# A change to a kernel

A Trainium2 kernel in raw Bass. Each change is traced through the code before it is run; then its result is given, and at the end why.

## The inputs

From the reference program:

~~~python
D_MODEL = 1024
BATCH = 1
SEQ = 512
DEPTH = 1
MEM_LEN = 256
HEAD_DIM = 64
CHUNK = 128
A_GROUPS = 4
A_WIDTH = D_MODEL // 2
A_GROUP_W = A_WIDTH // A_GROUPS
SWA_HEADS = 4
SWA_KV_HEADS = 2
SWA_WIDTH = SWA_HEADS * HEAD_DIM
SWA_KV_WIDTH = SWA_KV_HEADS * HEAD_DIM
WINDOW = 128
MEM_HEADS = 4
MEM_WIDTH = MEM_HEADS * HEAD_DIM
MIX_WIDTH = A_WIDTH + SWA_WIDTH + MEM_WIDTH
IN_WIDTH = 2 * A_WIDTH + SWA_WIDTH + 2 * SWA_KV_WIDTH + MEM_WIDTH + MIX_WIDTH
N_BUCKETS = 32
MAX_DISTANCE = 128
EPS = 1e-6
NEG = -1e30
CHUNK_2 = 64
Q_BLOCK = 128
N_HEADS = 16
N_KV_HEADS = 4
ROPE_DIM = HEAD_DIM // 4
ROPE_THETA = 500000.0
IDX_HEADS = 8
IDX_DIM = 64
TOPK_MAX = 256
SSD_D_INNER = 2 * D_MODEL
SSD_HEAD_DIM = 64
SSD_HEADS = SSD_D_INNER // SSD_HEAD_DIM
SSD_GROUPS = 4
SSD_STATE = 128
SSD_CONV = 4
SSD_XBC = SSD_D_INNER + 2 * SSD_GROUPS * SSD_STATE
N_EXPERT_GROUPS = 4
EXPERTS_PER_GROUP = 8
EXPERT_TOPK = 2
EXPERT_HIDDEN = 256
Q_W = N_HEADS * HEAD_DIM
IN_PROJ_W = sum(SPLITS)
def setup_inputs(seed=0):
    out = dict(first_inputs(seed))
    for name, value in second_inputs(seed + 1).items():
        if name != "x":
            out[name + "_2"] = value
    return out
def setup_inputs(seed=0):
    import zlib
    import numpy as np
    out = dict(_drawn_inputs(seed))
    spreads = {}
    factors = {'mem_norm_g': 4.134,
     'v_norm_b': 4.674,
     'attn_sinks': 4.891,
     'attn_norm_2': 2.69,
     'q_norm_2': 8.0,
     'k_norm_2': 7.108,
     'idx_k_norm_2': 5.445,
     'conv_b_2': 2.752,
     'ssd_norm_2': 3.827,
     'ffn_norm_2': 2.819,
     'b_route_group_2': 4.547,
     'b_route_expert_2': 5.974,
     'd_skip_2': 2.997}
    for name, (base, spread) in spreads.items():
        noise = np.random.default_rng([zlib.crc32(name.encode()), seed]).standard_normal(out[name].shape)
        drawn = base * np.exp(spread * noise) if base else spread * noise
        out[name] = __import__('jax').numpy.asarray(drawn.astype(out[name].dtype))
    for name, factor in factors.items():
        out[name] = (out[name] * factor).astype(out[name].dtype)
    return out
~~~

## The kernel

This version passes the check below. Parts that the changes do not touch are left out, as marked.

~~~python
from contextlib import ExitStack
import numpy as np
import concourse.bass as bass
from concourse import mybir
F32 = mybir.dt.float32
F32R = mybir.dt.float32r
ALU = mybir.AluOpType
ACT = mybir.ActivationFunctionType
AX = mybir.AxisListType
P = 128
S = 512
D = 1024
TT = S // P
KC = D // P
# ... lines 15 to 24 left out
N_EXP = 32
HID = 256
CAP = P // 2
PAIRS = N_EXP // 2
# ... lines 29 to 34 stand in the diff
N_ROWS_A, N_ROWS_B = 72, 96
BANKS = 4
ALL = (0, 1, 2, 3)
class Turns:
# ... lines 39 to 41 left out
    def take(self, banks=None):
        s = self.k % 2
        self.k += 1
        if banks is None:
# ... lines 46 to 64 left out
def pair_of(step):
    return PAIRS + (step // 3 - 1) % OVER_PAIRS if step % 3 == 2 else 2 * (step // 3) + step % 3
# ... lines 67 to 88 left out
def bc(ap, axis, n):
    a = ap.unsqueeze(axis)
    shape = list(a.shape)
    shape[axis] = n
    return a.broadcast_to(shape)
# ... lines 94 to 97 left out
def program(nc, d, out):
    w1, w2 = d["w_in"][0], d["w_in_2"][0]
    x1_dram = nc.dram_tensor("x1_scratch", [S, D], F32, kind="Internal").ap()
# ... lines 101 to 106 stand in the diff
    with ExitStack() as ctx:
        def sb(name, shape, dt=F32):
            return ctx.enter_context(nc.sbuf_tensor(name, shape, dt))
        def sem(name):
            return ctx.enter_context(nc.semaphore(name))
        ident, tri, flip, ones = (sb(n, [P, P]) for n in ("ident", "tri", "flip", "ones"))
        cols = sb("cols", [P, N_ROWS_A + N_ROWS_B])
        cos, sin = sb("cos", [P, TT, 8]), sb("sin", [P, TT, 8])
        order = sb("order", [P, 8])
        iota, token = sb("iota", [P, P]), sb("token", [P, 2 * TT])
        row_u = sb("row_u", [P, STEPS], mybir.dt.uint32)
# ... lines 118 to 123 stand in the diff
        dt_b, a_log, d_skip = sb("dt_b", [P, 32]), sb("a_log", [P, 32]), sb("d_skip", [P, 32])
        b_rt = sb("b_rt", [P, 36])
        w_rt = sb("w_rt", [P, KC, 36])
        st = sb("st", [P, 10, 64])
        top = sb("top", [P, 2, 8])
        sm = sb("sm", [P, 6, 4, 4])
        q_rope, q_col = sb("q_rope", [P, 4, TT, 8]), sb("q_col", [P, 1])
        ps = [ctx.enter_context(nc.psum_tensor(f"ps{i}", [P, 4, 512], F32)) for i in range(2)]
# ... lines 132 to 137 stand in the diff
            return [ps[1 - HOME[base]][:, 2 * (b % 2) + h % 2, 256 * (h // 2):256 * (h // 2 + 1)] for h in range(4)]
        base = -(-nc.sbuf_base // 64) * 64
        assert base + ARENA * 1024 <= nc.sbuf_top, (base, nc.sbuf_top)
        def at(name, kib, shape, dt=F32):
            size = int(np.prod(shape[1:])) * 4
            assert kib * 1024 + size <= ARENA * 1024, name
            return nc.alloc_sbuf_tensor_at(name, shape, dt, offset=base + int(kib * 1024))
        xres = at("xres", 0, [P, TT, D])
# ... lines 146 to 149 left out
        xn = at("xn", 16, [P, TT, D])
# ... lines 151 to 159 left out
        memb = at("memb", 64, [P, 2, D])
# ... lines 161 to 165 left out
        post_g = at("post_g", 102, [P, D])
# ... lines 167 to 198 left out
        z_first = at("z_first", 100, [P, TT, 512])
# ... lines 200 to 205 left out
        sz = [at(f"sz{g}", k, [P, TT, 512]) for g, k in enumerate((64, 48, 56, 88.25))]
        both = at("both", 64, [P, 4, 512])
        junk3 = at("junk3", 96.25, [P, 512])
        hT = [at(f"hT{i}", k, [P, HALF, S]) for i, k in enumerate((166, 182))]
        xn2, junk4 = at("xn2", 150, [P, TT, D]), at("junk4", 16, [P, D])
# ... lines 211 to 218 left out
        tabf = at("tabf", 144, [P, 4, STEPS])
# ... lines 220 to 223 left out
        w_gu = [at(f"w_gu{i}", k, [P, 2, KC, HID]) for i, k in enumerate((22, 46, 70, 94, 118, 142))]
        w_dn = [at(f"w_dn{i}", k, [P, 2, D]) for i, k in enumerate((38, 62, 86, 110, 134, 158))]
# ... lines 226 to 231 stand in the diff
        def gain(name, k):
            return cols[:, ROWS_A[name] + k:ROWS_A[name] + k + 1]
# ... lines 234 to 264 left out
        dt_step, dt_act = sem("dt_step"), sem("dt_act")
        acs_ready, e_ready, m_ready = sem("acs_ready"), sem("e_ready"), sem("m_ready")
# ... lines 267 to 273 stand in the diff
        recip_ready, x_act, x_dve, y_act, y_dve = (sem(n) for n in ("recip_ready", "x_act", "x_dve", "y_act", "y_dve"))
        rt_step, rt_act = sem("rt_step"), sem("rt_act")
        x2_turned, h_dve, h_act, over_made, over_ready = (sem(n) for n in ("x2_turned", "h_dve", "h_act", "over_made", "over_ready"))
        rows_saved, table_ready = sem("rows_saved"), sem("table_ready")
        xg_in, y_out = ([sem(f"{n}{i}") for i in range(3)] for n in ("xg_in", "y_out"))
        gu_in, dn_in = ([sem(f"{n}{i}") for i in range(6)] for n in ("gu_in", "dn_in"))
        turned, xT_ready, gu_done, sa_ready, act_ready = (sem(n) for n in ("turned", "xT_ready", "gu_done", "sa_ready", "act_ready"))
# ... lines 281 to 286 stand in the diff
        JOBS = 38
        LO_CHUNKS = 6 * KC + HALF
# ... lines 289 to 302 left out
        more_params = [
# ... lines 304 to 306 left out
            (order[:], d["c_order"]), (iota[:], d["c_iota"]), (token[:], d["c_token"]),
# ... lines 308 to 321 left out
        for half in range(2):
# ... lines 323 to 325 left out
        def _(sp):
# ... lines 327 to 343 left out
            sp.dma_start(xres[:], d["x"][0].rearrange("(t p) n -> p t n", p=P)).then_inc(x_in, 16)
# ... lines 345 to 349 left out
            for h in range(4):
                shifted = bass.AP(bias_dram.tensor, h * 384, [[1, P], [1, 256]])
# ... lines 352 to 356 left out
            for h in range(2):
                rows = slice(512 * h, 512 * (h + 1))
# ... lines 359 to 362 left out
            for c0 in (KV2, Q2, Q2 + 512, GA2, GB2, GA2 + 512, GB2 + 512, XBC2 + 2048):
                halves(w2, 0, c0)
                if c0 == KV2:
                    sp.wait_ge(tile_ready, TT)
                    sp.dma_start(x1_dram.rearrange("(t p) n -> p t n", p=P), xres[:]).then_inc(x1_saved, 16)
# ... lines 368 to 375 left out
            for i in range(2, 6):
# ... lines 377 to 392 stand in the diff
            for i in range(2):
                sp.dma_start(sgb[:, 4 * i:4 * i + 4, :], gates_dram[i]).then_inc(sgb_back, 16)
# ... lines 395 to 397 left out
            sp.dma_start(xres[:], x1_dram.rearrange("(t p) n -> p t n", p=P)).then_inc(x1_back, 16)
# ... lines 399 to 413 left out
                down(e, e)
# ... lines 415 to 420 stand in the diff
                for h in range(2):
                    gate_up(2 * i + h, 2 * (i % 2) + h)
# ... lines 423 to 437 stand in the diff
            tile = [0, 0]
# ... lines 439 to 441 left out
            everything = slice(None)
# ... lines 443 to 460 left out
            def feature_chunks(x=x_parts, chunks=4, n=S, more=None, ready=None, banks=None):
                s, turn = job(banks)
                for half in range(2):
                    b = weights()
                    for m in range(chunks):
                        if half == 0 and m in (banks or ()):
                            turns.bank(m, turn)
                        for k in range(HALF):
                            if ready is not None and m == 0:
# ... lines 470 to 472 left out
                            last = matmul3(pe, ps[s][:, m, 0:n], w, parts(x, everything, HALF * half + k, slice(0, n)),
# ... lines 474 to 732 left out
            for n in range(1, TT):
                for h4 in range(1 if n == 1 else 2):
                    s = turns.take(ALL if h4 else None)
                    for h in range(8 if n == 1 else 4):
                        i = 4 * h4 + h
                        lanes = slice(HD * (i % 2), HD * (i % 2 + 1))
                        place = ps[s][:, 2 * (h % 2) + h // 4, 256 * (h // 2 % 2):256 * (h // 2 % 2 + 1)] if n == 1 else ps[s][:, h, 0:P * (n + 1)]
# ... lines 740 to 900 left out
            pe.wait_ge(rt_step, 1)
# ... lines 902 to 908 left out
            pe.wait_ge(rt_step, 3)
# ... lines 910 to 914 left out
            halves = (slice(0, CAP), slice(CAP, P))
# ... lines 916 to 926 left out
            def down_half():
                pe.wait_ge(actT_ready, HALF_STEP + 1)
                pe.wait_ge(dn_in[4], 16)
                pe.wait_ge(y_ready, HALF_STEP)
# ... lines 931 to 933 left out
                last.then_inc(dn_done, 1)
            def turn_slot(s):
# ... lines 936 to 938 left out
                for k in range(KC):
                    last = pe.transpose(p_rows[:, k // 4, P * (k % 4):P * (k % 4 + 1)], xg[s % 3][:, k:D:KC], ident[:])
# ... lines 941 to 950 left out
            def down(s):
                if s == HALF_STEP:
                    return down_half()
# ... lines 954 to 966 stand in the diff
            for s in range(STEPS):
# ... lines 968 to 970 left out
                project(s)
# ... lines 972 to 978 stand in the diff
                if s > 0:
                    down(s - 1)
                    if s + 2 < STEPS:
# ... lines 982 to 985 left out
                else:
                    for f in range(2):
# ... lines 988 to 993 stand in the diff
                for k in range(HALF):
                    nc.gpsimd.tensor_copy(hi[:, b, k, 0:n], stage[:, b, k, 0:n])
                pool.drain()
                for k in range(HALF):
                    last = nc.gpsimd.tensor_tensor(lo[:, b, k, 0:n], stage[:, b, k, 0:n], hi[:, b, k, 0:n].bitcast(F32), ALU.subtract)
# ... lines 999 to 1010 left out
            for i in range(1, JOB_SMALL):
                split_job(i, 256 if i == JOB_MQ else 512)
                if i == JOB_MQ + 3:
# ... lines 1014 to 1017 left out
                    for c in range(HALF):
                        last = nc.gpsimd.tensor_tensor(lo[:, c], yT[:, c], hi[:, c].bitcast(F32), ALU.subtract)
# ... lines 1020 to 1029 left out
            for b in (0, 1):
                nc.gpsimd.memset(xg[b][:], 0.0)
            def gather(s):
                q = pair_of(s)
                nc.gpsimd.indirect_dma_start(xg[s % 3][:], None, rows_dram, bass.IndirectOffsetOnAxis(ap=row_u[:, q:q + 1], axis=0),
                                             bounds_check=S - 1, oob_is_err=False).then_inc(xg_in[s % 3], 16)
            def slots(o):
                return (0,) if o == OVER_PAIRS - 1 else (0, 1)
            def overflow_gate_up(s):
                o = pair_of(s) - PAIRS
                for h in slots(o):
                    where = bass.IndirectOffsetOnAxis(ap=over_u[:, 2 * o + h:2 * o + h + 1], axis=0)
                    for c, w in ((0, e_gate), (1, e_up)):
                        nc.gpsimd.indirect_dma_start(w_gu[4 + h][:, c].rearrange("p k n -> p (k n)"), None,
                                                     w.rearrange("e (p k) n -> (e p) (k n)", p=P), where,
                                                     bounds_check=N_EXP * P - 1, oob_is_err=False).then_inc(gu_in[4 + h], 16)
            def overflow_down(s):
                o = pair_of(s) - PAIRS
                for h in slots(o):
                    where = bass.IndirectOffsetOnAxis(ap=over_u[:, 2 * o + h:2 * o + h + 1], axis=0)
                    nc.gpsimd.indirect_dma_start(w_dn[4 + h][:].rearrange("p f n -> p (f n)"), None,
                                                 e_down.rearrange("e (p f) n -> (e p) (f n)", p=P), where,
                                                 bounds_check=N_EXP * P - 1, oob_is_err=False).then_inc(dn_in[4 + h], 16)
            def scatter(s):
                q = pair_of(s)
                p = CAP if s == HALF_STEP else P
                pool.wait_ge(y_ready, s + 1)
                nc.gpsimd.indirect_dma_start(y_dram, bass.IndirectOffsetOnAxis(ap=out_u[0:p, q:q + 1], axis=0), yg[s % 3][0:p], None,
                                             bounds_check=2 * S - 1, oob_is_err=False).then_inc(y_out[s % 3], 16)
            pool.drain()
            pool.wait_ge(rows_saved, 16 * TT)
            pool.wait_ge(table_ready, 1)
# ... lines 1062 to 1075 stand in the diff
                        pool.wait_ge(gu_done, s)
                        overflow_gate_up(s + 2)
# ... lines 1078 to 1085 stand in the diff
            turns = Turns(A, turn_full, turn_free)
            for dst, src in params[0::2]:
                A.dma_start(dst, src).then_inc(par_in, 16)
            def norm(rows, n, junk, k):
# ... lines 1090 to 1093 left out
                A.activation(st[:, 1, k:k + n], st[:, 0, k:k + n], ACT.Sqrt, scale=1.0 / D, bias=st[:, 9, 0:1]).then_inc(rms_ready, 1)
            def high_parts(name, first=0, n=S, chunks=KC):
                for c0 in range(0, chunks, 4):
                    s = turns.see()
                    for c in range(4):
                        A.activation(hi[:, c0 + c, 0:n], ps[s][:, c, 0:n], ACT.Copy, scale=gain(name, first + c0 + c))\
                            .then_inc(hi_ready, 1)
            def by_bank(one, done=None):
# ... lines 1102 to 1104 left out
                for m in range(BANKS):
                    if turn in pieces and m < BANKS - 1:
                        A.wait_ge(bank_full, pieces[turn] + m + 1)
                    elif turn in pieces:
# ... lines 1109 to 1117 left out
            def softmax(b, base, width, src, dst, sinks_too, factors=None):
                k = b % 4
                A.wait_ge(max_ready, base + b + 1)
                for h in range(4):
                    last = A.activation(dst[:, h, 0:width], src[h][:, 0:width], ACT.Exp, bias=sm[:, 2, k, h:h + 1],
                                        scale=factors[:, h:h + 1] if factors is not None else 1.0, accum_out=sm[:, 1, k, h:h + 1])
# ... lines 1124 to 1126 left out
            def norm_tile(t, junk, k, base):
# ... lines 1128 to 1130 left out
                A.activation(st[:, 1, k + t:k + t + 1], st[:, 0, k + t:k + t + 1], ACT.Sqrt, scale=1.0 / D, bias=st[:, 9, 0:1]).then_inc(root_ready, 1)
# ... lines 1132 to 1145 left out
            A.activation(mv[:], ps[s][:, 2:4, 0:MEM], ACT.Copy).then_inc(mkv_ready, 1)
# ... lines 1147 to 1165 left out
            A.activation(st[:, 4, 0:16], st[:, 3, 0:16], ACT.Sqrt, scale=1.0 / P, bias=st[:, 9, 0:1]).then_inc(rms_ready, 1)
# ... lines 1167 to 1170 left out
            A.activation(mqT[:], ps[s][:, 0:2, :], ACT.Copy, scale=HD ** -0.5).then_inc(qkv1_ready, 2)
# ... lines 1172 to 1176 left out
            def turned_probabilities(b, base, width, dst):
                p_t = p_views[HOME[base]][1]
                A.wait_ge(t_full, 2 * (base + b) + 2)
                A.activation(dst[:, 2:4, 0:width], p_t[:, :, 0:width], ACT.Copy).then_inc(pT_ready[1], 1)
            def shares(b, base, dst):
# ... lines 1182 to 1186 left out
                A.activation(dst[:, b % n, :], p_r[:, 0:256], ACT.Copy).then_inc(share_ready, 1)
# ... lines 1188 to 1201 left out
            for j in (4, 6):
                A.wait_ge(y1_gated, j // 2 - 1)
                A.activation(hi[:, j:j + 2, :], yT[:, j:j + 2, :], ACT.Copy).then_inc(hi_ready, 2)
            for c in range(1):
# ... lines 1206 to 1209 left out
                A.activation(xn[:, :, 0:512], ps[s][:], ACT.Copy).then_inc(wo_ready, 1)
# ... lines 1211 to 1214 left out
            for t in range(TT):
# ... lines 1216 to 1221 left out
                A.activation(st[:, 1, 8 + t:9 + t], st[:, 0, 20 + t:21 + t], ACT.Sqrt, scale=1.0 / D, bias=st[:, 0, 8 + t:9 + t]).then_inc(post_root, 1)
# ... lines 1223 to 1227 left out
            A.activation(small[:], ps[s][0:SMALL, 0, :], ACT.Copy).then_inc(small_turned, 1)
            A.drain().then_inc(turn_free[s], BANKS)
            s = turns.see()
            A.activation(iqt[:, 1:TT], ps[s][:, 1:TT], ACT.Copy).then_inc(iq_ready, 1)
            A.drain().then_inc(turn_free[s], BANKS)
            s = turns.see()
            A.activation(smt[:], ps[s][:, 3, 0:TT * SMALL].rearrange("p (t n) -> p t n", t=TT), ACT.Copy).then_inc(small_ready, 1)
            A.drain().then_inc(turn_free[s], BANKS)
            A.wait_ge(sq_ready, 1)
            A.activation(st[:, 4, 16:20], st[:, 3, 16:20], ACT.Sqrt, scale=1.0 / HD, bias=st[:, 9, 0:1]).then_inc(rms_ready, 1)
            s = turns.see()
            A.activation(iqT[:, :, P:S], ps[s][:, :, P:S], ACT.Copy, scale=HD ** -0.5).then_inc(iqT_ready, 1)
            A.activation(ikT[:].rearrange("p (t n) -> p t n", t=TT), ps[s][:, :, 0:P], ACT.Copy).then_inc(iqT_ready, 1)
# ... lines 1241 to 1243 left out
            A.activation(st[:, 4, 20:36], st[:, 3, 20:36], ACT.Sqrt, scale=1.0 / HD, bias=st[:, 9, 0:1]).then_inc(rms_ready, 1)
# ... lines 1245 to 1273 left out
            A.activation(st[:, 7, 0:64], st[:, 6, 0:64], ACT.Sqrt, scale=1.0 / HD, bias=st[:, 9, 0:1]).then_inc(rms_ready, 1)
# ... lines 1275 to 1277 left out
            A.dma_start(gates_dram[0], gate_early[:]).then_inc(gate_saved[0], 16)
            gate_a(1)
            A.wait_ge(gate_saved[0], 16)
            for c in range(2):
                by_bank(lambda m, p: A.activation(qT2[:, 4 * c + m, :], p, ACT.Copy, scale=q_col[:, 0:1]), qT_ready)
            for i in range(16 + 2):
                if i < 16:
                    softmax(i, 8, P * (query_block(i) + 1), [pr2[:, i % 2, h] for h in range(4)], pr2[:, i % 2], False, q_factors(i))
                if i == 1:
                    by_bank(lambda m, p: A.activation(gate_next[:, m], p, ACT.Tanh, scale=0.5))
                    A.drain()
                    A.dma_start(gates_dram[1], gate_next[:]).then_inc(gate_saved[1], 16)
# ... lines 1290 to 1293 left out
                if b >= 0:
                    A.wait_ge(y_made, 8 + b + 1)
                    n, g = query_block(b), b % 4
                    A.activation(yah[:, 2 * g:2 * g + 2, P * n:P * (n + 1)],
                                 y2[:, b % 2, :].rearrange("p (c t) -> p c t", c=2), ACT.Copy).then_inc(yah_ready, 1)
            def into_conv(n):
# ... lines 1300 to 1302 left out
                A.activation(cpad[:, :, 3:3 + S], ps[s][:], ACT.Copy).then_inc(conv_in, 1)
# ... lines 1304 to 1307 left out
            def rows_back(dst):
                s = turns.see()
                A.activation(dst, ps[s][:], ACT.Copy).then_inc(xtok_ready, 1)
# ... lines 1311 to 1319 left out
            A.activation(dtt[:, 2], dtt[:, 1], ACT.Exp, scale=-1.0).then_inc(dt_act, 1)
# ... lines 1321 to 1325 left out
            into_conv(3)
            out_of_conv(3, xsT[0])
# ... lines 1328 to 1337 stand in the diff
                else:
                    s = turns.see()
                    A.wait_ge(mT_saved, 16)
                    A.activation(acs_rows[:], ps[s][:, 1, :], ACT.Copy)
                    A.drain().then_inc(acs_copied, 1)
                    s = turns.see()
# ... lines 1344 to 1350 stand in the diff
            turns.skip()
            A.wait_ge(acs_ready, 1)
            A.activation(acs[:, 1], acs[:, 1], ACT.Exp)
            A.activation(acs[:, 2], acs[:, 0], ACT.Exp, scale=-1.0)
            A.activation(acs[:, 3], acs[:, 3], ACT.Exp).then_inc(e_ready, 1)
            for c in range(TT):
                for half in range(2):
                    s = turns.see()
                    for h in range(16):
# ... lines 1360 to 1365 left out
                        elif h % 4 == 3:
# ... lines 1367 to 1375 left out
            def roots(r):
                k = 32 + 8 * r
                A.activation(st[:, 1, k:k + 8], st[:, 0, k:k + 8], ACT.Sqrt, scale=1.0 / 512, bias=st[:, 9, 0:1]).then_inc(rms_ready, 1)
            def scaled(r):
                A.wait_ge(recip_ready, 2 + r)
                for g in (2 * r, 2 * r + 1):
                    for t in range(2):
                        y = xtok[:, t, 512 * g:512 * (g + 1)]
                        last = A.activation(y, y, ACT.Copy, scale=st[:, 2, 32 + 4 * g + t:33 + 4 * g + t])
# ... lines 1385 to 1400 left out
            for c0 in (0, 4):
# ... lines 1402 to 1404 left out
                A.activation(hi[:, c0:c0 + 4, :], mT[:, c0:c0 + 4, :], ACT.Copy, scale=0.5).then_inc(hi_ready, 4)
            turns.skip(2)
            for t in range(TT):
                A.wait_ge(tile_ready, TT + t + 1)
                A.activation(junk4[:], xres[:, t, :], ACT.Square, accum_out=st[:, 0, 16 + t:17 + t])
# ... lines 1410 to 1414 left out
            for i in range(2):
                last = A.activation(hT[i][:, :, 2 * P:3 * P], ps[s][:, i, :].rearrange("p (c n) -> p c n", c=HALF), ACT.Copy)
            last.then_inc(h_act, 1)
            s = turns.see()
            A.activation(hT[0][:, :, 3 * P:4 * P], ps[s][:, 2, :].rearrange("p (c n) -> p c n", c=HALF), ACT.Copy).then_inc(h_act, 1)
            A.activation(st[:, 1, 16:20], st[:, 0, 16:20], ACT.Sqrt, scale=1.0 / D, bias=st[:, 9, 0:1]).then_inc(root_ready, 1)
            A.wait_ge(unit_ready, TT + 1)
            for t in range(TT):
                A.activation(xn2[:, t, :], xres[:, t, :], ACT.Copy, scale=st[:, 2, 16 + t:17 + t]).then_inc(tile_rows, 1)
            turns.skip(3)
            A.wait_ge(rt_step, 2)
            A.activation(rt[:, 1, :, 0:4], rt[:, 1, :, 0:4], ACT.Exp)
            A.activation(rt[:, 8, :, 0:1], rt[:, 8, :, 0:1], ACT.Exp).then_inc(rt_act, 1)
            def evacuate(s):
                A.wait_ge(dn_done, s + 1)
                if s >= 3:
# ... lines 1431 to 1447 stand in the diff
            his = [0]
            def units(dst, n, count, k):
# ... lines 1450 to 1457 left out
            def low_parts(name, first=0, n=S, chunks=KC):
                for c0 in range(0, chunks, 4):
                    s = turns.see()
                    for c in range(4):
                        his[0] += 1
                        V.wait_ge(hi_ready, his[0])
                        V.scalar_tensor_tensor(lo[:, c0 + c, 0:n], ps[s][:, c, 0:n], gain(name, first + c0 + c),
                                                      hi[:, c0 + c, 0:n].bitcast(F32), ALU.mult, ALU.subtract).then_inc(lo_ready, 1)
                    V.drain().then_inc(turn_free[s], BANKS)
            def rope(x, heads, tiles=range(TT), tables=None):
                some = slice(tiles[0], tiles[-1] + 1)
                a, b = x[:, :, :, 0:8], x[:, :, :, 8:16]
                c_a, s_a, c_b, s_b = (bc(tables[:, i, some] if tables is not None else (cos, sin)[i % 2][:, some], 2, heads) for i in range(4))
# ... lines 1471 to 1477 left out
                V.tensor_tensor(a, a, b_s_, ALU.subtract)
# ... lines 1479 to 1560 left out
            def values_used(b, base, dst, share):
# ... lines 1562 to 1564 left out
                V.tensor_tensor(dst, p_v[:, 0:256].rearrange("p (c t) -> p c t", c=2),
                                share[:, b % share.shape[1], :].rearrange("p (c t) -> p c t", c=2), ALU.mult).then_inc(y_made, 1)
# ... lines 1567 to 1600 left out
            for j in (4, 6):
                his[0] += 2
                V.wait_ge(hi_ready, his[0])
                V.tensor_tensor(lo[:, j:j + 2], yT[:, j:j + 2], hi[:, j:j + 2].bitcast(F32), ALU.subtract).then_inc(lo_ready, 2)
# ... lines 1605 to 1612 left out
            V.tensor_scalar(st[:, 0, 8:12], st[:, 0, 8:12], 1.0 / D, EPS, ALU.mult, ALU.add).then_inc(ss_ready, 1)
            V.tensor_tensor(xn[:, :, 0:512], xn[:, :, 0:512], bc(post_g[:, 0:512], 1, TT), ALU.mult)
            for t in range(TT):
# ... lines 1616 to 1627 left out
                V.scalar_tensor_tensor(xres[:, t, :], xn[:, t, :], r, xres[:, t, :], ALU.mult, ALU.add).then_inc(tile_ready, 1)
# ... lines 1629 to 1675 left out
            for n in range(1, TT):
                w = P * (n + 1)
                row = score[:, n - 1, 0:w]
# ... lines 1679 to 1717 left out
            for i in range(16 + 3):
# ... lines 1719 to 1729 left out
                if i == 3:
                    V.wait_ge(gate_saved[1], 16)
# ... lines 1732 to 1773 left out
            V.tensor_scalar(dtt[:, 4], dtt[:, 3], 1.0, None, ALU.is_equal)
# ... lines 1775 to 1814 left out
            def from_state(c):
                V.tensor_tensor(heads(c), heads(c), yoff[:], ALU.add)
# ... lines 1817 to 1823 stand in the diff
                turns.skip(3)
                for g in range(4):
# ... lines 1826 to 1835 left out
                for g in range(BANKS):
                    lanes = slice(512 * g, 512 * (g + 1))
# ... lines 1838 to 1844 left out
                if c < TT - 1:
# ... lines 1846 to 1850 left out
                    for g in range(BANKS):
                        lanes = slice(512 * g, 512 * (g + 1))
# ... lines 1853 to 1885 left out
            for r in range(2):
                for c in range(2):
# ... lines 1888 to 1894 left out
                    if r == 1:
# ... lines 1896 to 1898 left out
                        V.scalar_tensor_tensor(lo[:, 4 * c:4 * c + 4], mT[:, 4 * c:4 * c + 4], 0.5, hi[:, 4 * c:4 * c + 4].bitcast(F32),
                                               ALU.mult, ALU.subtract).then_inc(lo_ready, HALF)
# ... lines 1901 to 1905 left out
            def residual(t):
# ... lines 1907 to 1910 left out
                V.tensor_tensor(xres[:, t, 512:D], xres[:, t, 512:D], ps[s][:, t, :], ALU.add).then_inc(tile_ready, 1)
# ... lines 1912 to 1978 left out
            V.tensor_tensor(picks[:, TT:2 * TT, :], hot[:, 0], hot[:, 1], ALU.add).then_inc(rt_step, 1)
            V.tensor_tensor(ge, gl, bc(gm, 2, 4), ALU.subtract)
            V.tensor_tensor(rt[:, 8, :, 0], m2, m1, ALU.subtract)
            V.drain().then_inc(rt_step, 1)
# ... lines 1983 to 1990 left out
            V.tensor_tensor(hot_c[:], pair, bc(token[:], 2, PAIRS), ALU.mult)
# ... lines 1992 to 1996 left out
            rank, row, far = pos[:, 0, :], pos[:, 1, :], pos[:, 2, :]
# ... lines 1998 to 2000 left out
            V.tensor_tensor(row, rank, pos[:, 3, :], ALU.add)
            V.drain()
            V.tensor_tensor(row, row, far, ALU.add)
            V.drain()
            V.tensor_tensor(hot_r[:], bc(iota[:], 1, 2 * TT), bc(row, 2, P), ALU.is_equal)
            V.drain().then_inc(rt_step, 1)
# ... lines 2007 to 2009 left out
            def table(first, n, p):
# ... lines 2011 to 2013 left out
                V.tensor_scalar(tab, v, 0.0, float(FAR), ALU.is_equal, ALU.mult)
# ... lines 2015 to 2018 left out
                V.tensor_copy(out_u[:, first:first + n], tab)
                V.tensor_tensor(row_u[:, first:first + n], tab, back_by, ALU.add)
# ... lines 2021 to 2028 left out
            V.drain()
# ... lines 2030 to 2036 stand in the diff
                    .then_inc(xT_ready, 1)
# ... lines 2038 to 2043 left out
            V.tensor_tensor(move, end, over, ALU.subtract)
# ... lines 2045 to 2047 left out
            place, column = pos[:, 4, :], pos[:, 5, :]
            V.tensor_reduce(place, flat, AX.X, ALU.add)
            V.tensor_scalar(far, rank, float(CAP), float(FAR), ALU.is_le, ALU.mult)
            V.drain()
            V.scalar_tensor_tensor(place, place, float(CAP), rank, ALU.mult, ALU.add)
            V.drain()
            V.scalar_tensor_tensor(place, place, -float(CAP + 1), far, ALU.add, ALU.add)
            V.drain()
            reached = rt[:, 4:6].rearrange("p a t n -> p (a t n)")[:, 0:2 * TT * OVER_PAIRS].rearrange("p (i q) -> p i q", q=OVER_PAIRS)
            V.tensor_tensor(reached, bc(starts[:], 1, 2 * TT), bc(place, 2, OVER_PAIRS), ALU.is_le)
# ... lines 2058 to 2062 left out
            V.scalar_tensor_tensor(row, column, -float(P), place, ALU.mult, ALU.add)
            V.tensor_tensor(reached, bc(iota[:, 0:OVER_PAIRS], 1, 2 * TT), bc(column, 2, OVER_PAIRS), ALU.is_equal)
            V.drain()
            V.tensor_tensor(hot_r[:], bc(iota[:], 1, 2 * TT), bc(row, 2, P), ALU.is_equal)
            V.tensor_tensor(over_c[:], reached, bc(token[:], 2, OVER_PAIRS), ALU.mult)
            V.drain().then_inc(rt_step, 1)
            V.tensor_tensor(ends[:], bc(end, 1, 2 * OVER_PAIRS), bc(iota[:, 0:2 * OVER_PAIRS], 2, N_EXP), ALU.is_le)
# ... lines 2070 to 2074 left out
            V.tensor_scalar(over_u[:], tabf[:, 3, 0:2 * OVER_PAIRS], token[:, 0:1], None, ALU.add)
            for s in range(STEPS):
                if s + 1 < STEPS:
                    V.wait_ge(gu_done, s + 1)
                    rows_slot(s + 1)
                V.wait_ge(sa_ready, s + 1)
                if s > 0:
# ... lines 2082 to 2097 stand in the diff
    nc = bacc.Bacc("TRN2", target_bir_lowering=False, num_devices=1)
    arrays = {n: np.ascontiguousarray(a) for n, a in inputs.items()}
    arrays.update(consts())
    d = {n: nc.dram_tensor(n, a.shape, mybir.dt.from_np(a.dtype), kind="ExternalInput").ap() for n, a in arrays.items()}
    out = nc.dram_tensor("out", [1, S, D], F32, kind="ExternalOutput").ap()
    program(nc, d, out)
    return run_bass_kernel_spmd(nc, [arrays], core_ids=[0]).results[0]["out"]
~~~

## The check

Each version is built for the chip and then run in the instruction-level simulator with its race detector on. The run must end, and the outputs must be finite and agree with the reference within bounds. A version can fail by a data race, a semaphore race, a deadlock, NaN or inf, wrong values, a read of memory that it has not written, or a refusal by the build. The simulator fills memory that was never written with NaN and refuses most reads of bytes that still belong to an earlier tile. The race detector takes semaphore waits and drains, with what follows from them, as order. Queue order serves between TensorE's matmuls and transposes, except in the row-tile case below; on another engine it does not order a compute instruction's write after an earlier compute instruction's read, whatever the distance. It also counts as data races, when nothing orders them, two engines on one PSUM bank and 32-partition quadrant, reads included; two matmuls from different row tiles of one tiling mode into one bank and quadrant; and two Pool instructions in which different Q7 cores both read or both write the same 16 partitions, the cores being counted from each operand's start partition. A wait on an engine's compute instruction covers its earlier compute instructions. Most reads of SBUF or PSUM bytes last written under another tensor's name are refused, padding included.

## Change 1, to the kernel above

~~~diff
--- before.py
+++ after.py
@@ -29,6 +29,7 @@
 OVER_PAIRS = ((2 * S) // (CAP + 1) + 1) // 2
 STEPS = PAIRS + OVER_PAIRS
 HALF_STEP = 2
+LAST = (STEPS - 2, STEPS - 1)
 assert 2 * OVER_PAIRS > (2 * S - 3) // CAP
 FAR = 8192
 ROWS_A = {"pre": 0, "mem": 8, "attn": 16, "ffn": 24, "ssd": 32, "conv_b": 48}
@@ -101,6 +102,7 @@
     bias_dram = nc.dram_tensor("bias_scratch", [4, 384], F32, kind="Internal").ap()
     rows_dram = nc.dram_tensor("rows_scratch", [S, D], F32, kind="Internal").ap()
     y_dram = nc.dram_tensor("y_scratch", [2 * S, D], F32, kind="Internal").ap()
+    share_dram = nc.dram_tensor("share_scratch", [2 * S, 1], F32, kind="Internal").ap()
     mT_dram = nc.dram_tensor("merged_scratch", [P, KC, S], F32, kind="Internal").ap()
     gates_dram = [nc.dram_tensor(f"gate_scratch{i}", [P, 4, 512], F32, kind="Internal").ap() for i in range(5)]
     e_gate, e_up, e_down = (d[n][0].rearrange("g e k n -> (g e) k n") for n in ("w_gate_2", "w_up_2", "w_down_2"))
@@ -118,6 +120,7 @@
         out_u = sb("out_u", [P, STEPS], mybir.dt.uint32)
         over_u = sb("over_u", [P, 2 * OVER_PAIRS], mybir.dt.uint32)
         share = sb("share", [P, 2, TT])
+        slot_share, slot_row = sb("slot_share", [P, 2]), sb("slot_row", [P, 3, TT])
         ffn_kp = sb("ffn_kp", [P, KC])
         sinks = sb("sinks", [P, 4])
         q_g, k_g, ik_g = sb("q_g", [P, HD]), sb("k_g", [P, HD]), sb("ik_g", [P, HD])
@@ -132,6 +135,9 @@
         p_over = ps[1][:, 3, 0:OVER_PAIRS]
         p_views = [(ps[1 - i], ps[i][:, 0:2, :], ps[i][:, 2, :], ps[i][:, 3, :]) for i in range(2)]
         HOME = {0: 0, 8: 1}
+        OUT_ORDER = [(c, t) for c in range(2) for t in range(TT)]
+        def p_out(c, t):
+            return ps[c][:, (t + 2 * c) % 4, :]
         def scores_of(b, base):
             if base:
                 return [ps[1 - HOME[base]][:, h, :] for h in range(4)]
@@ -226,6 +232,10 @@
         xg = [at(f"xg{i}", k, [P, D]) for i, k in enumerate((190, 194, 182))]
         yg = [at(f"yg{i}", k, [P, D]) for i, k in enumerate((166, 170, 174))]
         back = at("back", 22, [P, 2 * TT, D])
+        zero = at("zero", 158, [P, D])
+        place_r = [at(f"place_r{j}", 54 + 2 * j, [P, TT, P], F32R) for j in range(2)]
+        yl = [at(f"yl{j}", 58 + 4 * j, [P, 2, 512], F32R) for j in range(2)]
+        yh = [at(f"yh{j}", 166 + 4 * (LAST[j] % 3), [P, 2, 512], F32R) for j in range(2)]
         def q_factors(b):
             first = 16 * query_block(b) + 4 * (b % 4)
             return st[:, 8, first:first + 4]
@@ -267,7 +277,8 @@
         xd_ready, xe_ready, st_ready = sem("xd_ready"), sem("xe_ready"), sem("st_ready")
         mT_saved, mT_back, ssd_done, sgb_back = sem("mT_saved"), sem("mT_back"), sem("ssd_done"), sem("sgb_back")
         sz_back = [sem(f"sz_back{g}") for g in range(3)]
-        gate_saved = [sem(f"gate_saved{i}") for i in range(7)]
+        gate_saved = [sem(f"gate_saved{i}") for i in range(2)]
+        z_saved = sem("z_saved")
         acs_copied = sem("acs_copied")
         btok_done, bT_done = sem("btok_done"), sem("bT_done")
         mT_half, sz_ready, gated = sem("mT_half"), sem("sz_ready"), sem("gated")
@@ -281,6 +292,7 @@
         act_turned, actT_ready, dn_done, y_ready = (sem(n) for n in ("act_turned", "actT_ready", "dn_done", "y_ready"))
         back_in = [sem(f"back_in{t}") for t in range(TT)]
         out_ready = sem("out_ready")
+        share_saved, slots_set, placing, out_full = sem("share_saved"), sem("slots_set"), sem("placing"), sem("out_full")
         out_done = sem("out_done")
         mT_ready = sem("mT_ready")
         yal_ready = sem("yal_ready")
@@ -377,16 +389,14 @@
                 halves(w2, 0, Z2 + 256 * i, 256)
             halves(w2, 0, Z2 + 1536)
             sp.wait_ge(btok_done, 1)
-            sp.wait_ge(gate_saved[2], 16)
+            sp.wait_ge(z_saved, 16)
             sp.dma_start(sz[0][:], gates_dram[2]).then_inc(sz_back[0], 16)
             sp.wait_ge(bT_done, 1)
-            for i in (3, 4):
-                sp.wait_ge(gate_saved[i], 16)
+            sp.wait_ge(z_saved, 48)
             sp.dma_start(sz[1][:], gates_dram[3]).then_inc(sz_back[1], 16)
             halves(d["w_ssd_branch_2"][0], 0, 0)
             sp.wait_ge(ssd_done, 1)
-            for i in (5, 6):
-                sp.wait_ge(gate_saved[i], 16)
+            sp.wait_ge(z_saved, 80)
             sp.dma_start(sz[2][:], gates_dram[4]).then_inc(sz_back[2], 16)
             for i in (0, 1):
                 sp.wait_ge(gate_saved[i], 16)
@@ -415,6 +425,10 @@
             for t in range(TT):
                 sp.wait_ge(tile_rows, t + 1)
                 sp.dma_start(rows_dram[P * t:P * (t + 1), :], xn2[:, t, :]).then_inc(rows_saved, 16)
+            sp.wait_ge(rt_step, 4)
+            for k in range(2):
+                for t in range(TT):
+                    sp.dma_start(share_dram[S * k + P * t:S * k + P * (t + 1), :], share[:, k, t:t + 1]).then_inc(share_saved, 16)
             for i in range(2, PAIRS):
                 s = step_of(i - 2)
                 sp.wait_ge(gu_done, s + 1)
@@ -423,15 +437,18 @@
                 sp.wait_ge(dn_done, s + 1)
                 for h in range(2):
                     down(2 * i + h, 2 * (i % 2) + h)
-            for b in range(3):
-                sp.wait_ge(y_out[b], 16 * (STEPS // 3))
+            sp.wait_ge(slots_set, 32)
+            for s in range(LAST[0] - 3, LAST[0]):
+                sp.wait_ge(y_out[s % 3], 16 * (s // 3 + 1))
+            sp.wait_ge(dn_done, LAST[0])
             for t in range(TT):
                 for k in range(2):
                     sp.dma_start(back[:, TT * k + t, :], y_dram[S * k + P * t:S * k + P * (t + 1), :]).then_inc(back_in[t], 16)
-            for t in range(TT):
-                sp.wait_ge(out_ready, t + 1)
-                sp.dma_start(out[0, P * t:P * (t + 1), :], xres[:, t, :]).then_inc(out_done, 16)
-            sp.wait_ge(out_done, 16 * TT)
+            for n, (c, t) in enumerate(OUT_ORDER):
+                sp.wait_ge(out_ready, n + 1)
+                half = slice(512 * c, 512 * (c + 1))
+                sp.dma_start(out[0, P * t:P * (t + 1), half], xres[:, t, half]).then_inc(out_done, 16)
+            sp.wait_ge(out_done, 16 * 2 * TT)
         @block.tensor
         def _(pe):
             turns = Turns(pe, turn_full, turn_free)
@@ -954,13 +971,22 @@
                 pe.wait_ge(actT_ready, s + 1)
                 for b in buffers(s):
                     pe.wait_ge(dn_in[b], 16 * loads(s, b))
-                if s > 0:
+                if s == LAST[1]:
+                    pe.wait_ge(placing, 3)
+                elif s > 0:
                     pe.wait_ge(y_ready, s)
                 for c in range(2):
                     for f in range(2):
                         for h, b in zip(halves, buffers(s)):
                             last = pe.matmul(p_dn[h, c, :], actT[:, f, h], w_dn[b][:, f, 512 * c:512 * (c + 1)], start=(f == 0), stop=(f == 1))
+                    if s in LAST and c == 0:
+                        last.then_inc(dn_done, 1)
                 last.then_inc(dn_done, 1)
+            def place(j, c, t):
+                for y in (yh[j], yl[j]):
+                    last = pe.matmul(p_out(c, t), place_r[j][:, t, :], y[:, c, :], start=(j == 0 and y is yh[0]), stop=(j == 1 and y is yl[1]))
+                if j == 1:
+                    last.then_inc(out_full, 1)
             pe.wait_ge(table_ready, 1)
             turn_slot(0)
             idle(ps[1][:, 2, 0:P], 8)
@@ -972,7 +998,7 @@
                 if s < 2:
                     turn_slot(s + 1)
                 if s == 0:
-                    pe.wait_ge(rt_step, 4)
+                    pe.wait_ge(rt_step, 5)
                     for i in range(2 * TT):
                         last = pe.matmul(p_over, hot_r[:, i, :], over_c[:, i, :], start=(i == 0), stop=(i == 2 * TT - 1))
                     last.then_inc(over_made, 1)
@@ -988,6 +1014,18 @@
                         last = pe.transpose(p_act[:, P * f:P * (f + 1)], act[:, f:HID:2], ident[:])
                 last.then_inc(act_turned, 1)
             down(STEPS - 1)
+            pe.wait_ge(placing, 3)
+            for c, t in OUT_ORDER[0:6]:
+                place(0, c, t)
+            pe.wait_ge(placing, 4)
+            for c, t in OUT_ORDER[0:4]:
+                place(1, c, t)
+            pe.wait_ge(placing, 5)
+            for c, t in OUT_ORDER[4:6]:
+                place(1, c, t)
+            for c, t in OUT_ORDER[6:8]:
+                for j in range(2):
+                    place(j, c, t)
         @block.gpsimd
         def _(pool):
             def split(b, n, hi=w_hi, lo=w_lo):
@@ -1062,14 +1100,23 @@
             for s in range(2):
                 gather(s)
             nc.gpsimd.memset(xg[2][:], 0.0)
+            nc.gpsimd.memset(zero[:], 0.0)
+            nc.gpsimd.memset(slot_share[:], 0.0)
             pool.drain()
             pool.wait_ge(over_ready, 1)
             gather(2)
             overflow_gate_up(HALF_STEP)
             overflow_down(HALF_STEP)
-            for s in range(STEPS):
+            for s in LAST:
+                q = pair_of(s)
+                nc.gpsimd.indirect_dma_start(y_dram, bass.IndirectOffsetOnAxis(ap=out_u[:, q:q + 1], axis=0), zero[:], None,
+                                             bounds_check=2 * S - 1, oob_is_err=False).then_inc(slots_set, 16)
+            for s in range(LAST[0] + 1):
                 if s + 3 < STEPS:
                     pool.wait_ge(turned, s + 1)
+                    if s + 3 in LAST:
+                        nc.gpsimd.memset(xg[s % 3][:], 0.0)
+                        pool.drain()
                     gather(s + 3)
                 if s > 0:
                     if s % 3 == 0:
@@ -1078,8 +1125,16 @@
                     scatter(s - 1)
                     if s % 3 == 0:
                         pool.wait_ge(dn_done, s)
+                        if s == 3:
+                            pool.wait_ge(slots_set, 32)
                         overflow_down(s + 2)
-            scatter(STEPS - 1)
+                if s == 4:
+                    pool.wait_ge(share_saved, 32 * TT)
+                    for j in range(2):
+                        q = pair_of(LAST[j])
+                        nc.gpsimd.indirect_dma_start(slot_share[:, j:j + 1], None, share_dram,
+                                                     bass.IndirectOffsetOnAxis(ap=out_u[:, q:q + 1], axis=0),
+                                                     bounds_check=2 * S - 1, oob_is_err=False).then_inc(slots_set, 16)
         @block.scalar
         def _(act_eng):
             A = act_eng
@@ -1328,10 +1383,10 @@
             def z_half(i):
                 s = turns.see()
                 place = gate_out[0]
-                A.wait_ge(gate_saved[2 + i], 16)
+                A.wait_ge(z_saved, 16 * (i + 1))
                 A.activation(place[:], ps[s][:, :, 0:256], ACT.Silu)
                 A.drain().then_inc(turn_free[s], BANKS)
-                A.dma_start(gates_dram[3 + i // 2][:, :, 256 * (i % 2):256 * (i % 2 + 1)], place[:]).then_inc(gate_saved[3 + i], 16)
+                A.dma_start(gates_dram[3 + i // 2][:, :, 256 * (i % 2):256 * (i % 2 + 1)], place[:]).then_inc(z_saved, 16)
             for j in range(4):
                 if j < 3:
                     into_conv(4 + j)
@@ -1344,7 +1399,7 @@
                     A.wait_ge(mT_saved, 16)
                     A.activation(z_first[:], ps[s][:], ACT.Silu)
                     A.drain().then_inc(turn_free[s], BANKS)
-                    A.dma_start(gates_dram[2], z_first[:]).then_inc(gate_saved[2], 16)
+                    A.dma_start(gates_dram[2], z_first[:]).then_inc(z_saved, 16)
                 rows_back(xtok[:, :, 512 * j:512 * (j + 1)])
                 if j < 3:
                     out_of_conv(4 + j, xsT[(1 + j) % 2])
@@ -1431,17 +1486,26 @@
                     A.wait_ge(y_out[s % 3], 16 * (s // 3))
                 p = CAP if s == HALF_STEP else P
                 A.activation(yg[s % 3][0:p].rearrange("p (c n) -> p c n", c=2), ps[1][0:p, 0:2, :], ACT.Copy).then_inc(y_ready, 1)
+            def high(s):
+                j = LAST.index(s)
+                A.wait_ge(slots_set, 64)
+                A.wait_ge(y_out[s % 3], 16 * (s // 3))
+                for c in range(2):
+                    A.wait_ge(dn_done, LAST[0] + 2 * j + c + 1)
+                    A.activation(yh[j][:, c], ps[1][:, c, :], ACT.Copy, scale=slot_share[:, j:j + 1]).then_inc(y_ready, 1)
             for s in range(STEPS):
                 A.wait_ge(gu_done, s + 1)
                 if s > 0:
                     A.wait_ge(act_ready, s)
                 n = HID // 2 if s == HALF_STEP else HID
                 A.activation(sa[:, 0:n], ps[0][:, 0, 0:n], ACT.Silu).then_inc(sa_ready, 1)
-                if s > 0:
+                if s - 1 in LAST:
+                    high(s - 1)
+                elif s > 0:
                     evacuate(s - 1)
                 A.wait_ge(act_turned, s + 1)
                 A.activation(actT[:].rearrange("p f n -> p (f n)")[:, 0:n], ps[0][:, 1, 0:n], ACT.Copy).then_inc(actT_ready, 1)
-            evacuate(STEPS - 1)
+            high(STEPS - 1)
         @block.vector
         def _(V):
             turns = Turns(V, turn_full, turn_free)
@@ -1817,7 +1881,7 @@
                 V.drain()
             products(0)
             V.wait_ge(e_ready, 1)
-            V.wait_ge(gate_saved[2], 16)
+            V.wait_ge(z_saved, 16)
             sh = state[:].rearrange("p (h d) -> p h d", h=32)
             for c in range(TT):
                 V.tensor_tensor(xd[:], heads(c), bc(dts[:, 0, c, :], 2, HD), ALU.mult).then_inc(xd_ready, 1)
@@ -2030,7 +2094,7 @@
             V.reciprocal(share[:, 0, :], p1)
             V.drain()
             V.tensor_tensor(share[:, 1, :], share[:, 0, :], rt[:, 8, :, 0], ALU.mult)
-            V.drain()
+            V.drain().then_inc(rt_step, 1)
             def rows_slot(s):
                 V.wait_ge(turned, s + 1)
                 V.tensor_tensor(xT[:], ps[0][:, 2:4, :].rearrange("p c (k t) -> p (c k) t", t=P), bc(ffn_kp[:], 2, P), ALU.mult)\
@@ -2082,16 +2146,50 @@
                     V.wait_ge(act_turned, s)
                 n = HID // 2 if s == HALF_STEP else HID
                 V.tensor_tensor(act[:, 0:n], sa[:, 0:n], ps[0][:, 0, n:2 * n], ALU.mult).then_inc(act_ready, 1)
+                if s == LAST[0]:
+                    for j in range(2):
+                        row = slot_row[:, j, :]
+                        last = V.tensor_tensor(place_r[j][:], bc(iota[:], 1, TT), bc(row, 2, P), ALU.is_equal)
+                    last.then_inc(placing, 1)
+                if s == 3:
+                    for j in range(2):
+                        q = pair_of(LAST[j])
+                        V.tensor_copy(slot_row[:, 2, j:j + 1], row_u[:, q:q + 1])
+                        V.drain()
+                        V.tensor_scalar(slot_row[:, j, :], token[:, 0:TT], token[:, 0:1], slot_row[:, 2, j:j + 1], ALU.subtract, ALU.subtract)
+                        V.drain()
+                        V.tensor_scalar(slot_row[:, j, :], slot_row[:, j, :], -1.0, None, ALU.mult)
+                        V.drain()
                 if s == 0:
                     V.wait_ge(over_made, 1)
                     table(PAIRS, OVER_PAIRS, p_over).then_inc(over_ready, 1)
-            for t in range(TT):
+            def low(j, c):
+                V.wait_ge(y_ready, LAST[0] + 2 * j + c + 1)
+                V.scalar_tensor_tensor(yl[j][:, c], ps[1][:, c, :], slot_share[:, j:j + 1], yh[j][:, c].bitcast(F32), ALU.mult, ALU.subtract)\
+                    .then_inc(placing, 1)
+            def add_back(t):
                 V.wait_ge(back_in[t], 32)
                 for k in range(2):
-                    last = V.scalar_tensor_tensor(xres[:, t, :], back[:, TT * k + t, :], share[:, k, t:t + 1], xres[:, t, :], ALU.mult, ALU.add)
-                    if k == 0:
-                        V.drain()
-                last.then_inc(out_ready, 1)
+                    V.scalar_tensor_tensor(xres[:, t, :], back[:, TT * k + t, :], share[:, k, t:t + 1], xres[:, t, :], ALU.mult, ALU.add)
+                    V.drain()
+            def add_placed(c, t):
+                V.wait_ge(out_full, 1 + OUT_ORDER.index((c, t)))
+                half = slice(512 * c, 512 * (c + 1))
+                V.tensor_tensor(xres[:, t, half], xres[:, t, half], p_out(c, t), ALU.add).then_inc(out_ready, 1)
+            V.wait_ge(slots_set, 64)
+            V.wait_ge(dn_done, LAST[0])
+            for c in range(2):
+                low(0, c)
+            for t in range(2):
+                add_back(t)
+            for c in range(2):
+                low(1, c)
+            add_back(2)
+            for c, t in ((0, 0), (0, 1), (0, 2)):
+                add_placed(c, t)
+            add_back(3)
+            for c, t in ((0, 3), (1, 0), (1, 1), (1, 2), (1, 3)):
+                add_placed(c, t)
 def kernel(**inputs):
     import concourse.bacc as bacc
     from concourse.bass_utils import run_bass_kernel_spmd
~~~

### Trace

1. The hunks, in order.
- `LAST = (STEPS - 2, STEPS - 1)`: OVER_PAIRS = (1024//65 + 1)//2 = 8, STEPS = 24, LAST = (22, 23).
- New DRAM `share_dram` [1024,1]; new SBUF `slot_share` [P,2] and `slot_row` [P,3,4]; `OUT_ORDER`, `p_out`.
- New arena tiles: `zero` 158–162, `place_r` 54–58, `yl` 58–66, `yh` 170–174 and 174–178 KiB.
- Semaphores: five `gate_saved` become `z_saved`; `share_saved`, `slots_set`, `placing`, `out_full` added.
- SP: z waits; share stores; new guards for `back`; output stored in 8 halves.
- PE: `down` increments `dn_done` twice for LAST; `place`; `rt_step` wait 4→5; tail of placing matmuls.
- Pool: memsets, zero scatters to `y_dram`, xg memsets, share gathers; the last two scatters go.
- ACT: `z_saved`; `high`. DVE: `rt_step` increment, `slot_row`, `place_r`, `low`, `add_back`, `add_placed`.

2. Semaphore total and `z_saved`. Five semaphores leave, five arrive. `z_first` gives 16; `z_half(i)` waits `16 * (i + 1)` before its own save, so only one save is in flight at any time. SP's 16, 48 and 80 mean the first, +2 and +4 saves, matching the old indices [2], [3,4], [5,6]. Can a later save fill an earlier count? No: each is issued only after the previous full count.

3. `rt_step`. DVE order: picks 1, drain 2, first hot_r 3, share drain 4, second hot_r 5. PE now waits 5 for over_c, SP waits 4 for share. SP blocks there before loading pairs 2 and up. DVE's visible path to 4 runs through the routing and asks nothing of those loads. No cycle.

4. `zero` at 158 KiB. w_dn[5] is 158–166, and xn2 (150–166) was there before. Pool's memset follows `pool.wait_ge(rows_saved, 16 * TT)`, so the xn2 stores have read their bytes. First w_dn[5] load: step 2 is pair 23, with `slots(7)` = (0,), so only w_dn[4]. The next is `overflow_down(5)` at s = 3, preceded by `if s == 3: pool.wait_ge(slots_set, 32)`. The zero scatters have then finished reading. The names placed at 142–158 in the left-out lines cannot be checked; `zero` lies within xn2, which was live until the row stores.

5. `slots_set`. Two zero scatters give 32. The share gathers are issued at s = 4, after Pool itself waited for 32 at s = 3; so SP's 32 cannot be met by a gather, and 64 means all four. `share_saved`: 8 stores × 16 = 128 = `32 * TT`. out_u[:,15] exists at `table_ready`, out_u[:,22] at `over_ready`; both waits stand before use. `slot_share` is zeroed and drained first, so an out-of-bounds slot has weight 0.

6. `y_dram` coverage. pair_of(22) = 15 and pair_of(23) = 16 + 6 = 22. Their rows get zeros; steps 0 to 21 scatter the rest, s running to 22 with `scatter(s - 1)`. Rows are disjoint. SP waits y_out[1] ≥ 112 (step 19), y_out[2] ≥ 112 (20), y_out[0] ≥ 128 (21), plus slots_set 32: every row is written before `back` loads.

7. `back` 22–54 covers w_gu[0] (22–38), w_dn[0] (38–46), part of w_gu[1] (46–62). Pair 14, step 21, is their last user; step 22 uses buffers 2, 3 and step 23 uses 4, 5. `sp.wait_ge(dn_done, LAST[0])` = 22 comes from down(21), which also covers project(21) ahead of it on PE. Closed.

8. `place_r` 54–58 is in w_gu[1]. DVE writes it at s = 22 after `gu_done` ≥ 23, so project(21) is past. yl[0] (w_gu[1]) and yl[1] (62–66, w_dn[1]) are written after DVE's `wait_ge(dn_done, LAST[0])`. Closed.

9. `slot_row` values. Made at s = 3 from row_u: is row_u[:,22] ordered? DVE has by then waited for gu_done of step 2, whose weights Pool loads only after `over_ready`. Result: −((128t) − row) = row − 128t, since the shared offset in token[:,0] cancels. iota is zero-based, as the overflow path's place − 128·column uses it. `place_r[j][slot,t,n]` is one exactly where the slot's token is 128t + n; an empty slot holds about FAR and matches nothing. Each step is drained; both pointer scalars are F32. As stationary operand [slots, tokens] its orientation gives out[token, column].

10. `dn_done`, `y_ready`, `placing`. down(21) makes 22; down(22) 23, 24; down(23) 25, 26. `high` waits 22 + 2j + c + 1 = 23, 24, 25, 26. evacuate(0..21) leaves y_ready 22, `high` raises it to 26; `low` waits 23 to 26. `placing`: 1 from place_r, 2, 3 from low(0), 4, 5 from low(1). down(22) waits y_ready 22; down(23) waits placing 3.

11. Is there a deadlock around step 23? DVE's loop ends with act(23); PE issues down(22), then the transposes, then blocks in down(23) on placing 3. ACT runs high(22) before actT(23). DVE's low(0) needs only high(22) and slots_set 64. So 3 arrives. add_back(0) and add_back(1) stand before low(1), but need only scatters through 21, whose y_ready 22 is already there. It ends.

12. `yh` over yg. yh[0] = yg[1], last scattered at step 19: high(22) waits y_out[1] ≥ 16·7. yh[1] = yg[2], step 20: y_out[2] ≥ 112. yg[0] (step 21) is untouched. ACT writes yh before DVE or PE reads it.

13. PSUM banks. p_out(0,t) is ps[0] bank t; (1,0), (1,1) are ps[1] banks 2, 3; (1,2), (1,3) are ps[1] banks 0, 1.
The first six j = 0 groups avoid down(23)'s banks 0, 1. ps[0]'s readers are past: down(23) waited actT_ready 24, act(23) preceded the transposes, and the x rows were evacuated before project(23).
The last two groups follow placing 5, hence both low(1) reads and ACT's.
PE c = 1 runs in bank 1 while ACT reads bank 0; DVE follows ACT by y_ready.
Every group keeps its own bank, with `start` only on j = 0 yh; the Trainium skill says that flag clears just that 2 KiB bank over the written quadrants, so interleaving across banks keeps partial sums.

14. Operands and finiteness. `low` takes one PSUM input, an SBUF scalar and SBUF in1; Pool touches no PSUM; placing matmuls have F32R on both sides with 512 columns. `yh + yl` restores the product's precision. For steps 22, 23 xg is zeroed after `turned` (s = 19, 20) and drained before the gather, so empty slots give zero times a zero share. Weights of an unused overflow slot were read before too; their loading follows the same lines.

15. Output. out_full counts 1 to 8 in OUT_ORDER; DVE adds (0,0), (0,1), (0,2), then add_back(3), then the rest in that order. add_back(2) precedes (0,2). Every add_back ends with a drain. SP waits out_ready n + 1 and stores that half; later writes touch other halves or tiles. out_done 16·8 matches.

16. The fixed tiles grow by 56 bytes plus padding; the arena bound is left out, so no sum can be formed. No failure was found. The riskiest new access is `zero` under w_dn[5], closed by `pool.wait_ge(slots_set, 32)` at s = 3; next is reuse of ps[1] banks 0, 1, closed by `pe.wait_ge(placing, 5)`. The forecast is a pass, with hidden tile addresses the remaining doubt.

Verdict before the run: it passes the check (chance of passing: 81 in 100).

### Result

The version passed the check. It also gave the right result on a Trainium2 chip.

## Why change 1 passed

A near version was refused by the build:

~~~text
ValueError: Your last dimension for share_scratch ap.ap=[[1, 128], [128, 8]] isn't contiguous! This results in O(n) DMAs for 1 element each. Fix or silence with `dma_start(..., allow_slow_non_contiguous=True)` or `with nc.allow_non_contiguous_dma(reason=...)`, which add [1, 1] padding
  line 2199, in kernel: program(nc, d, out)
  line 337, in program: @block.sync
  line 429, in _: sp.dma_start(share_dram.rearrange("(a p) o -> p (a o)", p=P), share[:].rearrange("p k t -> p (k t)")).then_inc(share_saved, 16)
~~~

From that version to this one:

~~~diff
--- before.py
+++ after.py
@@ -427,5 +427,7 @@
                 sp.dma_start(rows_dram[P * t:P * (t + 1), :], xn2[:, t, :]).then_inc(rows_saved, 16)
             sp.wait_ge(rt_step, 4)
-            sp.dma_start(share_dram.rearrange("(a p) o -> p (a o)", p=P), share[:].rearrange("p k t -> p (k t)")).then_inc(share_saved, 16)
+            for k in range(2):
+                for t in range(TT):
+                    sp.dma_start(share_dram[S * k + P * t:S * k + P * (t + 1), :], share[:, k, t:t + 1]).then_inc(share_saved, 16)
             for i in range(2, PAIRS):
                 s = step_of(i - 2)
@@ -1128,5 +1130,5 @@
                         overflow_down(s + 2)
                 if s == 4:
-                    pool.wait_ge(share_saved, 16)
+                    pool.wait_ge(share_saved, 32 * TT)
                     for j in range(2):
                         q = pair_of(LAST[j])
~~~

Steps 22 and 23 no longer scatter their rows. PE places them with one-hot matmuls, so each slot's share must be gathered per partition from `share_dram`. The store feeding that gather is where a near version broke.

The near version wrote `share_dram.rearrange("(a p) o -> p (a o)", p=P)` in one DMA. Its DRAM access pattern, `[[1, 128], [128, 8]]` in the message, ends in 8 elements 128 apart, and the build refused that non-contiguous last dimension.

Here `share_dram[S * k + P * t:S * k + P * (t + 1), :]` takes `share[:, k, t:t + 1]`, so each store's DRAM side is 128 consecutive elements, and the build accepts it. The deciding rule is the message's; the Trainium skill's DMA page adds only that a strided last dim costs one descriptor per element. Each slice still moves 4 bytes per partition.

Eight stores of 16 make 128, which `pool.wait_ge(share_saved, 32 * TT)` waits for before the gathers. Keeping the old wait of 16 with eight stores would not itself count all of them (not run).

Elsewhere, `pool.wait_ge(slots_set, 32)` at s = 3 protects `zero`, and `pe.wait_ge(placing, 5)` protects banks 0 and 1 of `ps[1]`.

The trace in hindsight. The forecast was right. 

Steps 4, 11 and 13 carried the pass: the `zero` reuse, the step 23 wait chain and the eight output banks recount correctly. Step 5 recounted the share stores rightly (8 × 16 = 128) but never asked whether their access patterns are legal, and step 14's operand check passed them by; that is the risk the near version met.

Step 4 left tiles at 142–158 unseen and step 16 the arena bound; the accepted build and clean run settle both for this version. Step 9's zero-based iota was inferred, and step 14 leaned on unchanged loading for unused overflow weights; the right result supports both.

To carry over. When a change adds a small DMA through a rearranged DRAM view, write out the last dimension's step and count: the build refused a last dimension of 8 elements 128 apart and accepted slices of 128 consecutive elements. If one store becomes several, recount the wait on its semaphore.
